# A change to a kernel

A Trainium2 kernel in raw Bass. Each change is traced through the code before it is run; then its result is given, and at the end why.

## The inputs

From the reference program:

~~~python
D_MODEL = 1024
BATCH = 1
SEQ = 256
DEPTH = 2
CHUNK = 64
Q_BLOCK = 128
EPS = 1e-6
ML_HEADS = 4
ML_HD = 256
ML_W = ML_HEADS * ML_HD
ML_CONV = 4
GLA_HEADS = 4
GLA_DK = 64
GLA_DV = 128
GLA_WK = GLA_HEADS * GLA_DK
GLA_W = GLA_HEADS * GLA_DV
GLA_RANK = 16
GLA_TAU = 16.0
DSA_HEADS = 4
DSA_HD = 128
DSA_W = DSA_HEADS * DSA_HD
IDX_HEADS = 8
IDX_DIM = 64
TOPK_MAX = 256
REL_BUCKETS = 32
REL_MAX_DIST = 128
D_MIX = ML_W + GLA_W + DSA_W
COLUMN_LAYOUT = (
    ('ml_q', ML_W), ('ml_k', ML_W), ('ml_v', ML_W), ('ml_o', ML_W), ('ml_z', ML_W),
    ('ml_i', ML_HEADS), ('ml_f', ML_HEADS),
    ('gla_q', GLA_WK), ('gla_k', GLA_WK), ('gla_v', GLA_W), ('gla_a', GLA_RANK), ('gla_r', GLA_W),
    ('dsa_q', DSA_W), ('dsa_k', DSA_W), ('dsa_v', DSA_W), ('dsa_z', DSA_W),
    ('idx_q', IDX_HEADS * IDX_DIM), ('idx_k', IDX_DIM), ('idx_w', IDX_HEADS),
)
N_IN = sum(width for _, width in COLUMN_LAYOUT)
DEPTH_2 = 1
D_FF = 2816
A_HEADS = 8
A_HEAD_DIM = 64
def setup_inputs(seed=0):
    out = dict(first_inputs(seed))
    for name, value in second_inputs(seed + 1).items():
        if name != "x":
            out[name + "_2"] = value
    return out
def setup_inputs(seed=0):
    import zlib
    import numpy as np
    out = dict(_drawn_inputs(seed))
    spreads = {}
    factors = {'ml_conv_b': 6.504,
     'ml_b_i': 64.0,
     'ml_norm_g': 4.247,
     'gla_b_a': 8.0,
     'gla_norm_g': 6.184,
     'dsa_q_g': 8.0,
     'dsa_k_g': 8.0,
     'rel_bias': 3.843,
     'ffn1_norm_2': 3.202,
     'mix_norm_2': 3.166,
     'gmlp_ln_g_2': 8.0,
     'gmlp_ln_b_2': 51.002,
     'gmlp_b_s_2': 4.285,
     'b_gate_2': 8.0,
     'ffn2_norm_2': 3.488}
    for name, (base, spread) in spreads.items():
        noise = np.random.default_rng([zlib.crc32(name.encode()), seed]).standard_normal(out[name].shape)
        drawn = base * np.exp(spread * noise) if base else spread * noise
        out[name] = jnp.asarray(drawn.astype(out[name].dtype))
    for name, factor in factors.items():
        out[name] = (out[name] * factor).astype(out[name].dtype)
    return out
~~~

## The kernel

This version passes the check below. Parts that the changes do not touch are left out, as marked.

~~~python
from contextlib import ExitStack
import numpy as np
import concourse.bass as bass
from concourse import mybir
F32 = mybir.dt.float32
F32R = mybir.dt.float32r
I32 = mybir.dt.int32
ALU = mybir.AluOpType
ACT = mybir.ActivationFunctionType
AX_X = mybir.AxisListType.X
P = 128
D = 1024
T = 256
KT = D // P
LAYERS = 2
EPS = 1e-6
RAW = 5
# ... lines 18 to 28 stand in the diff
MIX_IN_SLOTS, GATE_SLOTS, BRANCH_SLOTS, MIX_OUT_SLOTS = 20, 16, 8, 8
FFN1_AT = LAYERS * LAYER_SLOTS
MIX_AT = FFN1_AT + FFN_SLOTS
# ... lines 32 to 35 left out
def slots_until(r):
    if r < R_GV:
        return r + 1
    if r < R_MQ:
# ... lines 40 to 46 stand in the diff
def m_slots(r):
    return r + 1 if r < 8 else 12 if r < 10 else 16 if r < 12 else r + 5
def m_results_at(p):
    return [r for r in range(32) if m_slots(r) == p + 1]
assert slots_until(R_END - 1) == IN_SLOTS and m_slots(31) == MIX_IN_SLOTS + GATE_SLOTS
# ... lines 52 to 64 left out
C_LEV = 3 * P
C_SEL = C_LEV + (LEVELS - 1) * P
C_CAUS = C_SEL + 4 * P
C_END = C_CAUS + 3 * P
HOT = 384
YS = 4
V_G, V_MG, V_GG, V_DQ, V_DK, V_GAINS = 0, 8, 16, 20, 21, 22
V_CW, V_CB, V_GB, V_BI, V_BF, V_WA = 22, 86, 102, 104, 105, 106
V_END = V_WA + 256
U_F1, U_MIX, U_F2, U_FIN, U_GAINS, U_B = 0, 8, 16, 24, 32, 32
U_END = U_B + 16
# ... lines 76 to 79 left out
N_UPDATES = 4
FINAL = LAYERS + 3
FINAL_AT = (LAYERS + 1) * (KT // 2)
class Steps:
    def __init__(self, eng, sem):
        self.eng, self.sem, self.n = eng, sem, 0
    def __call__(self, ins):
# ... lines 87 to 95 stand in the diff
        def sb(name, shape, dt=F32):
            return ctx.enter_context(nc.sbuf_tensor(name, shape, dt))
        def sem(name):
            return ctx.enter_context(nc.semaphore(name))
        raw = sb("raw", [P, RAW, SLOT])
        ring = sb("ring", [P, RING, 2, SLOT], F32R)
        const = sb("const", [P, C_END])
        par = sb("par", [P, V_END])
        par2 = sb("par2", [P, U_END])
        gains = sb("gains", [P, V_GAINS])
        gains2 = sb("gains2", [P, U_END])
        rb = sb("rb", [32, 4])
# ... lines 108 to 110 left out
        var = sb("var", [P, 1024])
        rms = sb("rms", [P, 1024])
        iw = sb("iw", [P, 2, 8])
        aT = sb("aT", [P, 2, 4])
# ... lines 115 to 132 left out
        ex = sb("ex", [P, 4, T])
# ... lines 134 to 139 left out
        xn = y[:, 0:8, :]
        rows = mq[:, 6, :]
# ... lines 142 to 145 left out
        qe, ke = qke[:, 0, :, :, :], qke[:, 1, :, :, :]
# ... lines 147 to 149 left out
        gate = gat[:, :].rearrange("p (r t) -> p r t", r=6)
        G_I, G_F, G_E, G_CUM, G_M, G_FM = range(6)
        G_LF, G_A = G_F, G_I
# ... lines 153 to 160 left out
        hot = emr[0:32, :, :].rearrange("p a t -> p (a t)")[:, 0:HOT]
        ps = [ctx.enter_context(nc.psum_tensor(f"ps{b}", [P, 512], F32)) for b in range(8)]
        var_ps, rms_ps = ps[7][:, 0:T], ps[7][:, T:2 * T]
        def xn_ps(k):
            return ps[4 + k // 2][:, k % 2 * T:(k % 2 + 1) * T]
        bias_rows = nc.dram_tensor("bias_rows", [4, P, HOT], F32)
# ... lines 167 to 175 stand in the diff
        conv_out conv_e mqk_in ms mp mnum hj hsq hssq hvar hrms
        sum_out x_new ffn_e ffn_h a_ps a_max a_e a_p a_T a_T_ev a_pv a_pv_ev
        at_done wT_in wT_cut ln_in ge_t ge_e ge_done ln_v ln_r vln sg sg_done mo_e merged stored""".split()
        S = {n: sem(n) for n in names}
        slot_in = [sem(f"slot_in{s}") for s in range(RAW)]
        lo = [sem(f"lo{s}") for s in range(RAW)]
        x_in = [sem(f"x_in{c}") for c in range(N_UPDATES)]
        def both(r):
            return r.rearrange("p (o t) -> p o t", o=1).broadcast_to((P, 2, T))
        block = ctx.enter_context(nc.Block())
        @block.sync
        def _(sp):
# ... lines 188 to 203 stand in the diff
                return g
            for g in range(RAW, TOTAL_SLOTS):
                sp.wait_ge(lo[g % RAW], g // RAW)
                fetch(g, stored_at(g))
# ... lines 208 to 215 stand in the diff
        def _(pool):
            def split(p, reg=0, per=0):
                g = p + RING
                if not on_vector(p):
                    pool.wait_ge(S["hi"], reg * per + (g + 1))
                    for a in range(0, SLOT, SLOT // 2):
                        half = slice(a, a + SLOT // 2)
                        last = pool.tensor_tensor(ring[:, g % RING, 1, half], raw[:, g % RAW, half],
# ... lines 224 to 235 stand in the diff
                    pool.tensor_tensor(dec[:, h, 2 * P:3 * P], dec[:, h, 2 * P:3 * P], tri,
                                       ALU.mult).then_inc(S["dec_m"], 1)
# ... lines 238 to 247 left out
                jobs = {31: [(decay_mask, 0)], 33: [(decay_mask, 1)], 35: [(decay_mask, 2)],
# ... lines 249 to 262 left out
            pool.wait_ge(S["par2_in"], 16)
# ... lines 264 to 267 left out
            for g in range(8):
                last = pool.tensor_tensor(wT[:, g, :], wT[:, g, :], tri, ALU.mult)
            last.then_inc(S["wT_cut"], 1)
# ... lines 271 to 287 stand in the diff
                log_and_exp()
                act.wait_ge(ready, count)
                step(act.activation(r, v, ACT.Ln))
                act.activation(r, r, ACT.Exp, scale=-0.5).then_inc(done, 1)
            def root(v, r, ready, count, done):
                act.wait_ge(ready, count)
                act.activation(r, v, ACT.Sqrt).then_inc(done, 1)
            def split(p, reg=0, per=0):
                g = p + RING
                if p >= 0:
                    act.wait_ge(S["slots_used"], reg * per + (p + 1))
                act.wait_ge(slot_in[g % RAW], reg * (16 * per // RAW) + 16 * (g // RAW + 1))
                act.activation(ring[:, g % RING, 0, :], raw[:, g % RAW, :], ACT.Copy).then_inc(S["hi"], 1)
            def squares(n, last=False):
                for b in range(4):
                    act.wait_ge(S["x_new"], n * N_UPDATES + (b + 1))
                    act.activation(ps[3][:, :] if b == 0 and not last else sqs[:, b * 512:(b + 1) * 512],
                                   x[:, 2 * b:2 * b + 2, :].rearrange("p a t -> p (a t)"), ACT.Square)\
                        .then_inc(S["sq"], 1)
            def early(n, g, col, ks=range(KT)):
                for k in ks:
                    if n is None:
                        act.wait_ge(x_in[k // 2], 16)
                    else:
                        act.wait_ge(S["x_new"], n * N_UPDATES + (k // 2 + 1))
                    act.activation(xs[:, k, 0, :], x[:, k, :], ACT.Identity, scale=g[:, col + k:col + k + 1])\
                        .then_inc(S["u_hi"], 1)
            def factor(n):
                inverse_root(n, var_ps, rms[:, 0:T], S["var0"], n + 1, S["rms0"])
            def norm(n, g, col, used):
                for k in range(KT):
                    act.wait_ge(S["x_f"], n * (KT // 2) + (k // 2 + 1))
                    if k < KT - 1:
                        act.wait_ge(S["xs_free"], n * (KT - 1) + (k + 1))
                    else:
# ... lines 323 to 345 stand in the diff
                    act.activation(gate[0:4, G_I, :], rows[0:4, :], ACT.Identity, bias=par[0:4, V_BI:V_BI + 1])
                    act.activation(gate[0:4, G_F, :], rows[32:36, :], ACT.Identity, bias=par[0:4, V_BF:V_BF + 1])
                    act.activation(ga[0:16, :], rows[64:80, :], ACT.Copy)
                    act.activation(iwr[0:8, :], rows[96:104, :], ACT.Copy).then_inc(S["evac"], 1)
                def early_result(r):
                    act.wait_ge(S["early"], it * EARLY + r + 1)
                    act.sem_inc(S["evac"], 1)
                def evacuate(r):
                    act.wait_ge(S["slots_used"], it * LAYER_SLOTS + slots_until(r))
# ... lines 355 to 363 left out
                    elif r < R_MQ:
                        ins = act.activation(dv[:, r - R_DV, :], src[:, :], ACT.Copy)
                    elif r < R_MV:
                        m = r - R_MQ
                        if m >= 2:
                            act.wait_ge(S["mqk_in"], it * 16 + (m - 1))
# ... lines 370 to 382 stand in the diff
                            act.wait_ge(S["mqk_in"], it * 16 + 16)
                        ins = act.activation(ex[:, m % 4, :], src[:, 0:T], ACT.Tanh, scale=0.5)
                    ins.then_inc(S["evac"], 1)
                def gate_softplus():
                    act.wait_ge(S["gatef"], it + 1)
                    step(act.activation(gate[0:4, G_E, :], gate[0:4, G_E, :], ACT.Exp, scale=-1.0))
                    act.activation(gate[0:4, G_E, :], gate[0:4, G_E, :], ACT.Ln, bias=1.0).then_inc(S["gateln"], 1)
                def index_relu(p):
                    if p == 0:
                        act.wait_ge(S["bias_out"], 16)
# ... lines 393 to 398 left out
                def forget_gate():
# ... lines 400 to 429 left out
                def dsa_square(w):
                    act.wait_ge(S["ssq"], it + 1)
                    act.wait_ge(S["evac"], it * R_END + R_DQ + 4 * w + 4)
# ... lines 433 to 435 left out
                def gla_square():
                    act.wait_ge(S["dl"], it * 3 + 3)
                    act.wait_ge(S["gout_ev"], it * 2 + 2)
# ... lines 439 to 445 stand in the diff
                def dsa_root():
                    inverse_root(it, kf[:], qf[:], S["dvar"], it + 1, S["drms"])
                def load_parameters():
                    act.wait_ge(S["mqk_in"], it * 16 + 16)
                    act.dma_start(par[:], d["par"][it + 1]).then_inc(S["par_in"], 16)
                def load_bias():
                    for u, (h0, nh, n, first) in enumerate(((0, 4, P, T - 1), (0, 2, T, P - 1), (2, 2, T, P - 1))):
                        src = bass.AP(bias_rows, h0 * P * HOT + first, [[HOT - 1, P], [P * HOT, nh], [1, n]])
                        act.dma_start(biasm[:, u, :].rearrange("p (h n) -> p h n", h=nh), src)\
                            .then_inc(S["bias_in"], 16)
# ... lines 456 to 475 left out
                def gla_root():
                    inverse_root(it, var[:, :], rms[:, :], S["gvar"], it + 1, S["grms"])
                def silu_tanh(m):
# ... lines 479 to 485 stand in the diff
                def ml_root(g):
                    inverse_root(it, var[:, 0:512], rms[:, 0:512], S["hvar"], it * 2 + g + 1, S["hrms"])
                jobs = {8: [(index_relu, 0)], 9: [(index_relu, 1), (forget_gate,)],
# ... lines 489 to 491 left out
                        25: [(dsa_exp, 0)],
# ... lines 493 to 506 stand in the diff
                split(1, it, LAYER_SLOTS)
                row_results()
                split(2, it, LAYER_SLOTS)
                split(3, it, LAYER_SLOTS)
                norm(it, gains, V_G, it * LAYER_SLOTS + EARLY)
# ... lines 512 to 537 left out
            def ffn(at, n, h_done, last):
                def gate_tanh(f):
                    act.wait_ge(S["ffn_t"], h_done + f + 1)
                    act.activation(ex[:, f % 2, :], ex[:, 2 + f % 2, :], ACT.Tanh, scale=0.5)\
                        .then_inc(S["ffn_e"], 1)
                def product_hi(f):
                    act.wait_ge(S["ffn_h"], h_done + f + 1)
                    act.activation(ys[:, f % YS, 0, :], ca[:, f % 2, :], ACT.Copy).then_inc(S["y_hi"], 1)
# ... lines 546 to 557 left out
                factor(n)
                act.preload_act_table(ACT.Tanh)
# ... lines 560 to 569 stand in the diff
                    act.wait_ge(S["par2_in"], 16)
                    early(n + 1, par2, U_MIX)
                squares(n + 1, last)
# ... lines 573 to 645 left out
            def merged(n):
# ... lines 647 to 649 left out
                act.activation(ys[:, n % YS, 0, :], mq[:, n, :], ACT.Copy).then_inc(S["y_hi"], 1)
# ... lines 651 to 661 left out
            early(4, par2, U_F2)
# ... lines 663 to 669 stand in the diff
        @block.vector
        def _(dve):
            step = Steps(dve, S["dve_steps"])
            tt, ts, stt = dve.tensor_tensor, dve.tensor_scalar, dve.scalar_tensor_tensor
            def flat(ap):
                return ap.rearrange("p a t -> p (a t)")
            def refine(v, r):
                step(tt(v, v, r, ALU.mult))
                step(tt(v, v, r, ALU.mult))
                step(stt(r, v, -3.0, r, ALU.add, ALU.mult))
            def mean_square(dst, src, n, done):
                ts(dst, src, 1.0 / n, EPS, ALU.mult, ALU.add).then_inc(done, 1)
            def split(p, reg=0, per=0):
                g = p + RING
                if on_vector(p):
                    dve.wait_ge(S["hi"], reg * per + (g + 1))
                    tt(ring[:, g % RING, 1, :], raw[:, g % RAW, :], ring[:, g % RING, 0, :].bitcast(F32),
                       ALU.subtract).then_inc(lo[g % RAW], 1)
            def early_lo(n, g, col, first=False):
                for k in range(KT):
                    dve.wait_ge(S["u_hi"], n * KT + (k + 1))
                    if first and k % 2 == 0:
                        dve.wait_ge(x_in[k // 2], 16)
                        dve.sem_inc(S["x_new"], 1)
# ... lines 694 to 703 left out
            def factor(n, copy=False):
                dve.wait_ge(S["ssq"], n + 1)
                mean_square(var_ps, ps[4][:, 0:T], D, S["var0"])
                dve.wait_ge(S["rms0"], n + 1)
                v, r = var_ps, rms[:, 0:T]
                step(tt(v, v, r, ALU.mult))
                step(tt(v, v, r, ALU.mult))
                if copy:
                    stt(rms_ps, v, -3.0, r, ALU.add, ALU.mult)
                step(stt(r, v, -3.0, r, ALU.add, ALU.mult))
# ... lines 714 to 717 left out
            def normed(n, pair):
# ... lines 719 to 721 left out
                else:
                    dve.wait_ge(S["x_f"], n * N_UPDATES + 3)
                    for k in range(6, 8):
                        ins = tt(xn_ps(k), x[:, k, :], rms_ps, ALU.mult)
                ins.then_inc(S["x_f"], 1)
            def norm_lo(n, g, col):
                for k in range(KT):
                    dve.wait_ge(S["x_hi"], n * KT + (k // 2 * 2 + 2))
                    stt(xs[:, k, 1, :], xn_ps(k), g[:, col + k:col + k + 1], xs[:, k, 0, :].bitcast(F32),
                        ALU.mult, ALU.subtract).then_inc(S["x_lo"], 1)
            def split_y(src, at, count):
                dve.wait_ge(S["y_hi"], count)
                tt(ys[:, at, 1, :], src, ys[:, at, 0, :].bitcast(F32), ALU.subtract).then_inc(S["y_lo"], 1)
            def update_x(n, slots, by):
                for b in range(4):
# ... lines 737 to 741 left out
                    ins = stt(dst, ps[4 + b][:, :], by, dst, ALU.mult, ALU.add)
# ... lines 743 to 761 stand in the diff
                    step(stt(gains[:, V_DK:V_DK + 1], par[:, V_DK:V_DK + 1], -0.5, par[:, V_DQ:V_DQ + 1],
                             ALU.mult, ALU.mult))
                def evacuated(r):
                    dve.wait_ge(S["evac"], it * R_END + r + 1)
                def gate_abs():
                    evacuated(0)
                    stt(gate[0:4, G_E, :], gate[0:4, G_F, :], -1.0, gate[0:4, G_F, :], ALU.mult, ALU.max).then_inc(S["gatef"], 1)
                def gate_scan():
                    dve.wait_ge(S["gateln"], it + 1)
# ... lines 771 to 773 left out
                    tt(gate[0:4, G_A, :], gate[0:4, G_I, :], gate[0:4, G_CUM, :], ALU.subtract).then_inc(S["arow"], 1)
                    dve.wait_ge(S["arow"], it * 3 + 1)
                    dve.tensor_tensor_scan(gate[0:4, G_M, :], gate[0:4, G_A, :], gate[0:4, G_A, :], 0.0,
                                           ALU.max, ALU.max).then_inc(S["arow"], 1)
                    dve.wait_ge(S["arow"], it * 3 + 2)
# ... lines 779 to 788 stand in the diff
                        dve.wait_ge(S["idx_relu"], it * 8 + h + 1)
# ... lines 790 to 800 left out
                def forget_abs():
                    dve.wait_ge(S["gl_x"], it + 1)
                    stt(gs[:, 1, :], gs[:, 0, :], -1.0, gs[:, 0, :], ALU.mult, ALU.max).then_inc(S["gl_abs"], 1)
# ... lines 804 to 899 left out
                def dsa_scale(u):
# ... lines 901 to 905 left out
                    r = lsum[:, c:c + nh].rearrange("p (h o) -> p h o", o=1).broadcast_to((P, nh, n))
                    tt(L, L, r, ALU.mult).then_inc(S["dl_p"], 1)
                def gla_mean():
# ... lines 909 to 918 stand in the diff
                def convolve(m):
                    evacuated(R_MQ + m)
                    w = par[:, V_CW + 4 * m:V_CW + 4 * m + 4]
                    dst = ca[:, m % 2, :]
                    bank = ps[(R_MQ + m) % 4]
                    for j in range(3):
# ... lines 925 to 927 left out
                        if j == 0:
                            ins.then_inc(S["tap"], 1)
                            if m:
                                conv_silu(m - 1)
                            dve.wait_ge(S["tap"], it * 16 + (m + 1))
# ... lines 933 to 935 left out
                def conv_silu(m):
                    dve.wait_ge(S["conv_e"], it * 16 + m + 1)
                    dst = mq[:, m, :] if m < 8 else mk[:, m - 8, :]
                    stt(dst, ex[:, m % 4, :], 1.0, ca[:, m % 2, :], ALU.add, ALU.mult).then_inc(S["mqk_in"], 1)
# ... lines 940 to 944 left out
                def ml_divide(h):
# ... lines 946 to 952 left out
                def ml_mean(g):
                    dve.wait_ge(S["hssq"], it * 2 + g + 1)
                    mean_square(var[:, 0:512], ps[7][:, :], 4 * 2 * P, S["hvar"])
                def ml_norm(g):
                    dve.wait_ge(S["hrms"], it * 2 + g + 1)
                    refine(var[:, 0:512], rms[:, 0:512])
                    for i in range(4):
                        k = 4 * g + i
                        ins = stt(y[:, 8 + k, :], y[:, 8 + k, :], gains[:, V_MG + k:V_MG + k + 1],
                                  rms[:, i // 2 * T:(i // 2 + 1) * T], ALU.mult, ALU.mult)
                    step(ins)
                def output_gate(r):
# ... lines 965 to 982 stand in the diff
                        17: [(level_distance, 1), (dsa_norm,)],
                        18: [(top, 1)], 19: [(top, 1)],
# ... lines 985 to 995 stand in the diff
                def early_result(r):
                    dve.wait_ge(S["slots_used"], it * LAYER_SLOTS + (r + 1))
                    if r == 0:
                        times_factor(rows[0:104, :], 0, 1.0)
                    elif r < R_IQ:
                        times_factor(ik[:], r, 1.0)
                    else:
                        times_factor(iq[:, r - R_IQ, :], r % 4, 0.125)
# ... lines 1004 to 1006 left out
                for c in range(N_UPDATES):
                    normed(it, c)
                for r in range(2, 4):
                    early_result(r)
                norm_lo(it, gains, V_G)
                gate_abs()
# ... lines 1013 to 1020 stand in the diff
                        convolve(p - MQ_SLOT)
# ... lines 1022 to 1028 stand in the diff
                    split(p, it, LAYER_SLOTS)
                dve.wait_ge(S["par_in"], it * 16 + 32)
                step(ts(gains[:, V_G:V_MG], par[:, V_G:V_MG], -0.5, None, ALU.mult))
                for i in range(OUT_SLOTS):
                    if i < OUT_SLOTS - 1:
                        split(IN_SLOTS + i, it, LAYER_SLOTS)
# ... lines 1035 to 1040 left out
            def ffn(at, n, h_done, y_done, last):
                def gate(f, slot):
                    dve.wait_ge(S["slots_used"], slot + 1)
                    stt(ex[:, 2 + f % 2, :], ps[2 * (f % 2)][:, 0:T], -0.5, rms[:, 0:T], ALU.mult, ALU.mult)\
                        .then_inc(S["ffn_t"], 1)
                def up(f, slot):
                    dve.wait_ge(S["slots_used"], slot + 1)
                    stt(ca[:, f % 2, :], ps[2 * (f % 2) + 1][:, 0:T], -0.5, rms[:, 0:T], ALU.mult, ALU.mult)\
                        .then_inc(S["ffn_u"], 1)
                def up_gate(f):
                    dve.wait_ge(S["ffn_u"], h_done + f + 1)
# ... lines 1052 to 1069 left out
                    product_lo(f)
                    next_split(p + 2)
# ... lines 1072 to 1084 stand in the diff
                if not last:
                    early_lo(n + 1, par2, U_MIX)
# ... lines 1087 to 1161 left out
            def early_result(r):
                dve.wait_ge(S["slots_used"], MIX_AT + r + 1)
                times_factor(dqk[:, r, :], r % 4, 0.125 if r < 4 else 1.0)
# ... lines 1165 to 1181 left out
            dve.wait_ge(S["evac"], LAYERS * R_END + 32)
# ... lines 1183 to 1199 left out
            update_x(3, FFN2_AT, 0.5)
            early_lo(4, par2, U_F2)
# ... lines 1202 to 1213 stand in the diff
            mm = pe.matmul
            def sum_squares(n):
                pe.wait_ge(S["sq_sum"], n + 1)
                for c in range(2):
                    last = mm(ps[4][:, 0:T], ones, sqs[:, c * T:(c + 1) * T], start=(c == 0), stop=(c == 1))
                last.then_inc(S["ssq"], 1)
            PARTS = ((0, 0), (0, 1), (1, 0))
            def tile_product(bank, half, slot, rhs, ks=range(KT), at=0, ready=None, freed=False):
# ... lines 1222 to 1224 left out
                for i, (k, wp, xp) in enumerate(order):
# ... lines 1226 to 1230 left out
                    if freed and (wp, xp) == PARTS[-1] and k < KT - 1:
                        last.then_inc(S["xs_free"], 1)
# ... lines 1233 to 1275 left out
            def early_ready(n):
                def ready(k, part):
                    if part == 0:
                        pe.wait_ge(S["u_hi"], n * KT + (k + 1))
                    else:
                        pe.wait_ge(S["u_lo"], n * KT + (k + 1))
                return ready
            def norm_ready(n):
                def ready(k, part):
                    if part == 0:
                        pe.wait_ge(S["x_hi"], n * KT + (k + 1))
                    else:
                        pe.wait_ge(S["x_lo"], n * KT + (k + 1))
# ... lines 1289 to 1322 stand in the diff
                        pe.wait_ge(S["gateT_ev"], it + 1)
                        pe.wait_ge(S["arow"], it * 3 + 3)
                    else:
                        pe.wait_ge(S["emr_in"], it * 4 + h)
                        pe.wait_ge(S["dec_d"], it * 4 + h)
                    sel = const[0:4, C_SEL + h * P:C_SEL + (h + 1) * P]
                    mm(ps[6][:, 0:T], sel, gate[0:4, G_M, :], start=True, stop=True)
                    mm(ps[6][:, T:2 * T], sel, gate[0:4, G_FM, :], start=True, stop=True)\
                        .then_inc(S["rows"], 1)
                def index_logits(p):
# ... lines 1333 to 1341 left out
                def forget_gate():
# ... lines 1343 to 1361 left out
                def level(lv):
# ... lines 1363 to 1371 left out
                    for tt in range(2) if lv < LEVELS else (0,):
                        for pr in range(2):
# ... lines 1374 to 1379 left out
                            for e in range(2):
                                rows = slice(64 * e, 64 * e + 64)
# ... lines 1382 to 1463 left out
                def ml_squares(g):
# ... lines 1465 to 1467 left out
                    sq = mq[:, 4 * g:4 * g + 4, :].rearrange("p (h c) t -> p h c t", h=2)
                    for c in range(2):
# ... lines 1470 to 1477 stand in the diff
                        24: [(dsa_logits, 0)], 25: [(dsa_logits, 1)], 27: [(dsa_logits, 2)],
# ... lines 1479 to 1485 left out
                for p in range(IN_SLOTS):
# ... lines 1487 to 1494 left out
                    else:
# ... lines 1496 to 1500 left out
                                         freed=(r == EARLY - 1)).then_inc(S["slots_used"], 1)
                        if r == 1:
# ... lines 1503 to 1509 stand in the diff
                pe.wait_ge(S["hvar"], it * 2 + 2)
                for i in range(OUT_SLOTS):
                    arrived(IN_SLOTS + i)
                    pe.wait_ge(S["y_lo"], it * OUT_SLOTS + (i + 1))
# ... lines 1514 to 1516 left out
            def ffn(at, n, h_done, y_done):
# ... lines 1518 to 1523 left out
                for f in range(2, FFN_TILES):
                    slot = at + 4 + 3 * (f - 2)
                    if f == 2:
                        pe.wait_ge(S["ffn_t"], h_done + 1)
                    else:
                        pe.wait_ge(S["y_lo"], y_done + f - 1)
# ... lines 1530 to 1547 left out
            def scores2(h):
                rows = slice(64 * (h % 2), 64 * (h % 2) + 64)
# ... lines 1550 to 1683 left out
def layer_weights(w, wo):
# ... lines 1685 to 1687 left out
    c, at = {}, 0
# ... lines 1689 to 1691 left out
    rows = np.zeros((D, P), np.float32)
# ... lines 1693 to 1703 left out
def kernel(**a):
# ... lines 1705 to 1715 left out
    both = in_tiles(np.concatenate([a["w_branch_attn_2"][0], a["w_branch_gmlp_2"][0]], 0))
# ... lines 1717 to 1721 left out
    par = np.zeros((LAYERS + 1, P, V_END), np.float32)
# ... lines 1723 to 1751 left out
~~~

## The check

Each version is built for the chip and then run in the instruction-level simulator with its race detector on. The run must end, and the outputs must be finite and agree with the reference within bounds. A version can fail by a data race, a semaphore race, a deadlock, NaN or inf, wrong values, a read of memory that it has not written, or a refusal by the build. The simulator fills memory that was never written with NaN and refuses most reads of bytes that still belong to an earlier tile.

## Change 1, to the kernel above

~~~diff
--- before.py
+++ after.py
@@ -18,11 +18,12 @@
 RING = 5
 SLOT = 1024
 R_IK, R_IQ, R_DQ, R_GQ, R_GK, R_GV, R_DV = 1, 2, 6, 14, 16, 18, 20
-R_MQ, R_MV, R_GR, R_DZ, R_MO, R_MZ, R_END = 22, 38, 42, 46, 50, 58, 66
+R_MQ, R_MV, R_DZ, R_GR, R_MO, R_MZ, R_END = 22, 38, 42, 46, 50, 58, 66
 MQ_SLOT = 26
-GATED = R_END - R_GR
+GATED = R_END - R_DZ
 IN_SLOTS, OUT_SLOTS = 74, 16
 EARLY, M_EARLY = 6, 8
+AWAKE = 3
 LAYER_SLOTS = IN_SLOTS + OUT_SLOTS
 FFN_TILES = 2816 // P
 FFN_SLOTS = 3 * FFN_TILES
@@ -40,7 +41,7 @@
         return 22 if r < R_DV else 26
     if r < R_MV:
         return r + 5
-    return (46 if r < R_MV + 2 else 50) if r < R_GR else r + 9
+    return (46 if r < R_MV + 2 else 50) if r < R_DZ else r + 9
 VALUE_SLOTS = {slots_until(r) - 4 + q: (r, q) for r in (R_GV, R_DV, R_MV, R_MV + 2) for q in range(4)}
 def results_at(p):
     return [r for r in range(R_END) if slots_until(r) == p + 1]
@@ -87,9 +88,6 @@
         self.n += 1
         ins.then_inc(self.sem, 1)
         self.eng.wait_ge(self.sem, self.n)
-    def restart(self):
-        self.eng.sem_clear(self.sem)
-        self.n = 0
 def build(nc, d, out):
     ctx = ExitStack()
     with ctx:
@@ -167,9 +165,9 @@
         ident = const[:, C_ID:C_ID + P]
         ones = const[:, C_ONE:C_ONE + P]
         tri = const[:, C_TRI:C_TRI + P]
-        names = """const_in par_in par2_in rb_in bias_ps bias_sb bias_out bias_in pads hi y_hi y_lo x_f x_hi b_hi b_lo kdiag kspread rest_in tap
+        names = """g_in const_in par_in par2_in rb_in bias_ps bias_sb bias_out bias_in pads hi y_hi y_lo x_f x_hi b_hi b_lo kdiag kspread rest_in tap
         dve_steps act_steps pool_steps slots_used evac gated
-        sq ssq var0 rms0 u_hi u_lo early xs_free sq_sum rms_last last_f x_g ffn_t ffn_u x_lo gatef gateln arow gateT gateT_ev rows dec_d dec_e dec_m emr_in
+        sq ssq var0 rms0 u_hi u_lo early xs_free sq_sum rms_last last_f x_g ffn_t ffn_u x_lo gatef gateln arow gateT gateT_ev iwT iwT_ev rows dec_d dec_e dec_m emr_in
         gl_ps gl_x gl_abs gl_ln gl_cum lev_d lev_e lev_q lev_k lev_ps lev_ev levx_ev
         gout gout_ev gsq gssq gvar grms idx_ps idx_relu idx_used pen
         dsq dssq dvar drms dqk_in dl_ps dl dl_max dl_e dl_p dT dT_ev dpv dpv_ev
@@ -188,16 +186,18 @@
             def fetch(g, slot):
                 sp.dma_start(raw[:, g % RAW, :], d["w"][slot]).then_inc(slot_in[g % RAW], 16)
             fetch(0, 0)
-            for c in range(2):
-                sp.dma_start(x[:, 2 * c:2 * c + 2, :], d["x"][:, 2 * c:2 * c + 2, :]).then_inc(x_in[c], 16)
+            sp.dma_start(x[:, 0:2, :], d["x"][:, 0:2, :]).then_inc(x_in[0], 16)
             fetch(1, 1)
-            for c in range(2, N_UPDATES):
+            for c in range(1, N_UPDATES):
                 sp.dma_start(x[:, 2 * c:2 * c + 2, :], d["x"][:, 2 * c:2 * c + 2, :]).then_inc(x_in[c], 16)
             for g in range(2, RAW):
                 fetch(g, g)
             sp.dma_start(const[:, C_LEV:], d["const"][:, C_LEV:]).then_inc(S["rest_in"], 16)
             sp.dma_start(par2[:], d["par2"]).then_inc(S["par2_in"], 16)
             def stored_at(g):
+                if g < FFN1_AT:
+                    p = g % LAYER_SLOTS
+                    return g + 4 if 50 <= p < 54 else g - 4 if 54 <= p < 58 else g
                 for at in (FFN1_AT, FFN2_AT):
                     if at + 4 <= g < at + FFN_SLOTS - 2:
                         return g + (1, 1, -2)[(g - at - 4) % 3]
@@ -208,8 +208,10 @@
             for k in range(0, KT, 2):
                 if k < KT - 2:
                     sp.wait_ge(S["x_f"], FINAL_AT + k // 2 + 1)
+                    if k == KT - 4:
+                        sp.wait_ge(S["last_f"], 1)
                 else:
-                    sp.wait_ge(S["last_f"], 1)
+                    sp.wait_ge(S["last_f"], 2)
                 sp.dma_start(out[:, k:k + 2, :], xn[:, k:k + 2, :]).then_inc(S["stored"], 16)
             sp.wait_ge(S["stored"], 16 * (KT // 2))
         @block.gpsimd
@@ -224,12 +226,10 @@
                                                   ring[:, g % RING, 0, half].bitcast(F32), ALU.subtract)
                     last.then_inc(lo[g % RAW], 1)
             pool.memset(ke[:, :, :, :].rearrange("p b a t -> p (b a t)"), 0.0).then_inc(S["pads"], 1)
+            for p in range(-RING + 1, 0):
+                split(p)
             pool.wait_ge(S["const_in"], 16)
-            pool.wait_ge(S["par_in"], 16)
-            split(-RING + 1)
-            for p in range(-RING + 2, 0):
-                split(p)
-            with pool.Fori(0, LAYERS) as it:
+            for it in range(LAYERS):
                 def decay_mask(h):
                     pool.wait_ge(S["dec_e"], it * 4 + h + 1)
                     pool.tensor_tensor(dec[:, h, 0:P], dec[:, h, 0:P], tri, ALU.mult)
@@ -271,17 +271,16 @@
             for p in range(MIX_AT + 12, FFN2_AT):
                 split(p)
             ffn(FFN2_AT)
-            pool.wait_ge(S["x_g"], 2)
+            pool.wait_ge(S["x_g"], 3)
             pool.wait_ge(S["rms_last"], 1)
+            pool.tensor_tensor(xn[:, KT - 3, :], xn[:, KT - 3, :], rms[:, 0:T], ALU.mult).then_inc(S["last_f"], 1)
             pool.tensor_tensor(xn[:, KT - 2:KT, :], xn[:, KT - 2:KT, :], both(rms[:, 0:T]), ALU.mult)\
                 .then_inc(S["last_f"], 1)
         @block.scalar
         def _(act):
             step = Steps(act, S["act_steps"])
-            act.dma_start(rb[:], d["rel"]).then_inc(S["rb_in"], 16)
-            act.dma_start(hot, d["hot"]).then_inc(S["rb_in"], 16)
-            act.dma_start(par[:], d["par"][0]).then_inc(S["par_in"], 16)
-            act.dma_start(const[:, 0:C_LEV], d["const"][:, 0:C_LEV]).then_inc(S["const_in"], 16)
+            act.preload_act_table_set("natural_log_exp_and_others")
+            act.dma_start(par[:, V_G:V_MG], d["par"][0][:, V_G:V_MG]).then_inc(S["g_in"], 16)
             def log_and_exp():
                 act.preload_act_table_set("natural_log_exp_and_others")
             def inverse_root(n, v, r, ready, count, done):
@@ -323,23 +322,26 @@
                         act.wait_ge(S["slots_used"], used)
                     act.activation(xs[:, k, 0, :], xn_ps(k), ACT.Identity, scale=g[:, col + k:col + k + 1])\
                         .then_inc(S["x_hi"], 1)
-            act.wait_ge(S["par_in"], 16)
+            act.wait_ge(S["g_in"], 16)
             split(-RING)
-            early(None, par, V_G, range(4))
+            act.dma_start(const[:, 0:C_LEV], d["const"][:, 0:C_LEV]).then_inc(S["const_in"], 16)
+            early(None, par, V_G, range(2))
             split(-RING + 1)
-            early(None, par, V_G, range(4, KT))
+            act.dma_start(rb[:], d["rel"]).then_inc(S["rb_in"], 16)
+            act.dma_start(hot, d["hot"]).then_inc(S["rb_in"], 16)
+            act.dma_start(par[:, V_MG:], d["par"][0][:, V_MG:]).then_inc(S["par_in"], 16)
+            early(None, par, V_G, range(2, KT))
             split(-RING + 2)
+            squares(0)
+            split(-RING + 3)
             for h in range(4):
                 act.wait_ge(S["bias_ps"], h + 1)
                 act.activation(relu4[:, h, :], ps[4 + h][:, 0:HOT], ACT.Copy).then_inc(S["bias_sb"], 1)
-            split(-RING + 3)
-            squares(0)
             act.wait_ge(S["bias_sb"], 4)
             act.dma_start(bias_rows.ap().rearrange("h p n -> p h n"), relu4).then_inc(S["bias_out"], 16)
             for p in range(-RING + 4, 0):
                 split(p)
-            with act.Fori(0, LAYERS) as it:
-                step.restart()
+            for it in range(LAYERS):
                 act.wait_ge(S["par_in"], it * 16 + 16)
                 def row_results():
                     act.wait_ge(S["early"], it * EARLY + 1)
@@ -370,13 +372,13 @@
                         ins = act.activation(ca[:, m % 2, :], src[:, 0:T], ACT.Identity,
                                              scale=par[:, V_CW + 4 * m + 3:V_CW + 4 * m + 4],
                                              bias=par[:, V_CB + m:V_CB + m + 1])
-                    elif r < R_GR:
+                    elif r < R_DZ:
                         m = r - R_MV
                         if m == 0:
                             act.wait_ge(S["lev_ps"], it * (LEVELS + 1) + LEVELS + 1)
                         ins = act.activation(mv[:, m % 2, m // 2 * 512:(m // 2 + 1) * 512], src[:, :], ACT.Copy)
                     else:
-                        m = r - R_GR
+                        m = r - R_DZ
                         if m >= 4:
                             act.wait_ge(S["gated"], it * GATED + m - 3)
                         else:
@@ -439,7 +441,7 @@
                     act.activation(sqs[:, 0:1024], y[:, 0:4, :].rearrange("p a t -> p (a t)"), ACT.Square)\
                         .then_inc(S["gsq"], 1)
                 def ml_square(g):
-                    act.wait_ge(S["gated"], it * GATED + (R_MO - R_GR + 4 * g + 4))
+                    act.wait_ge(S["gated"], it * GATED + (R_MO - R_DZ + 4 * g + 4))
                     act.activation(mq[:, 4 * g:4 * g + 4, :].rearrange("p a t -> p (a t)"),
                                    y[:, 8 + 4 * g:12 + 4 * g, :].rearrange("p a t -> p (a t)"), ACT.Square)\
                         .then_inc(S["hsq"], 1)
@@ -479,7 +481,7 @@
                     act.wait_ge(S["conv_out"], it * 16 + m + 1)
                     act.activation(ex[:, m % 4, :], ca[:, m % 2, :], ACT.Tanh, scale=0.5).then_inc(S["conv_e"], 1)
                 def y_tile(i):
-                    act.wait_ge(S["gated"], it * GATED + (8 if i >= 4 else i + 1) if i < 8 else it * GATED + (i + 9))
+                    act.wait_ge(S["gated"], it * GATED + (i + 5 if i < 4 else i - 3 if i < 8 else i + 9))
                     if i >= YS:
                         act.wait_ge(S["slots_used"], it * LAYER_SLOTS + (IN_SLOTS + i - YS + 1))
                     act.activation(ys[:, i % YS, 0, :], y[:, i, :], ACT.Copy).then_inc(S["y_hi"], 1)
@@ -493,14 +495,14 @@
                         26: [(dsa_exp, 1), (across,)], 28: [(gla_outs,), (dsa_exp, 2)],
                         29: [(dsa_turned, 0)], 30: [(dsa_turned, 1)], 31: [(dsa_turned, 2), (gla_root,)],
                         33: [(dsa_out, 0)], 35: [(dsa_out, 1)],
-                        50: [(load_parameters,)], 56: [(y_tile, 0)], 57: [(y_tile, 1)], 58: [(y_tile, 2)], 59: [(y_tile, 3)],
+                        50: [(load_parameters,)], 60: [(y_tile, 0)], 61: [(y_tile, 1)], 62: [(y_tile, 2)], 63: [(y_tile, 3)],
                         65: [(ml_root, 0)], 69: [(ml_root, 1)]}
                 for lv in range(1, LEVELS + 1):
                     jobs.setdefault(16 + lv, []).insert(0, (level_exp, lv))
                 jobs.setdefault(10, []).append((dsa_square, 0))
                 jobs[13].insert(0, (dsa_square, 1))
                 jobs[28].append((gla_square,))
-                jobs[62] = [(ml_square, 0)]
+                jobs[62].append((ml_square, 0))
                 jobs[66] = [(ml_square, 1)]
                 split(0, it, LAYER_SLOTS)
                 factor(it)
@@ -560,10 +562,10 @@
                 split(at + 1)
                 gate_tanh(0)
                 gate_tanh(1)
+                split(at + 2)
+                split(at + 3)
                 product_hi(0)
                 product_hi(1)
-                split(at + 2)
-                split(at + 3)
                 for f in range(2, FFN_TILES):
                     tile(f)
                 if not last:
@@ -663,7 +665,7 @@
             squares(4)
             split(FFN2_AT - 1)
             ffn(FFN2_AT, 4, FFN_TILES, True)
-            for k in range(KT - 2, KT):
+            for k in range(KT - 3, KT):
                 act.activation(xn[:, k, :], x[:, k, :], ACT.Identity, scale=gains2[:, U_FIN + k:U_FIN + k + 1])\
                     .then_inc(S["x_g"], 1)
             factor(FINAL)
@@ -743,19 +745,19 @@
                     ins.then_inc(S["x_new"], 1)
                 dve.wait_ge(S["x_new"], n * N_UPDATES + 2 * N_UPDATES)
             dve.wait_ge(S["pads"], 1)
-            dve.wait_ge(S["par_in"], 16)
+            dve.wait_ge(S["g_in"], 16)
             step(ts(gains[:, V_G:V_MG], par[:, V_G:V_MG], -0.5, None, ALU.mult))
             split(-RING)
             early_lo(0, par, V_G, True)
             split(-RING + 3)
             add_squares(0)
-            dve.wait_ge(S["const_in"], 16)
             dve.wait_ge(S["par2_in"], 16)
             ts(gains2[:, 0:U_GAINS], par2[:, 0:U_GAINS], -0.5, None, ALU.mult)
             ts(gains2[:, U_B:U_END], par2[:, U_B:U_END], 0.5, None, ALU.mult)
             dve.wait_ge(S["rest_in"], 16)
-            with dve.Fori(0, LAYERS) as it:
-                step.restart()
+            dve.wait_ge(S["const_in"], 16)
+            dve.wait_ge(S["par_in"], 16)
+            for it in range(LAYERS):
                 def layer_gains():
                     for a, b, by in ((V_MG, V_GG, -0.125), (V_GG, V_DQ, -0.25)):
                         ts(gains[:, a:b], par[:, a:b], by, None, ALU.mult)
@@ -779,10 +781,14 @@
                     tt(gate[0:4, G_FM, :], gate[0:4, G_CUM, :], gate[0:4, G_M, :], ALU.add).then_inc(S["arow"], 1)
                 def gate_columns():
                     dve.wait_ge(S["gateT"], it + 1)
-                    dve.tensor_copy(aT[:, :, :], ps[6][:, 0:8].rearrange("p (t h) -> p t h", t=2))
+                    dve.tensor_copy(aT[:, :, :], ps[6][:, 0:8].rearrange("p (t h) -> p t h", t=2))\
+                        .then_inc(S["gateT_ev"], 1)
+                    dve.wait_ge(S["gateT_ev"], it + 1)
+                def index_columns():
+                    dve.wait_ge(S["iwT"], it + 1)
                     ts(iw[:, :, :], ps[6][:, 8:24].rearrange("p (t h) -> p t h", t=2), 8.0 ** -0.5, None,
-                       ALU.mult).then_inc(S["gateT_ev"], 1)
-                    dve.wait_ge(S["gateT_ev"], it + 1)
+                       ALU.mult).then_inc(S["iwT_ev"], 1)
+                    dve.wait_ge(S["iwT_ev"], it + 1)
                 def index_sum(p):
                     for e in range(2):
                         h = 2 * p + e
@@ -909,10 +915,10 @@
                     dve.wait_ge(S["gssq"], it + 1)
                     ts(var[:, 0:512], ps[6][:, :], 1.0 / P, EPS, ALU.mult, ALU.add)
                     mean_square(var[:, 512:1024], ps[7][:, :], P, S["gvar"])
-                def gla_norm():
+                def gla_norm(c):
                     dve.wait_ge(S["grms"], it + 1)
-                    refine(var[:, :], rms[:, :])
-                    for h in range(4):
+                    refine(var[:, c * 512:(c + 1) * 512], rms[:, c * 512:(c + 1) * 512])
+                    for h in range(2 * c, 2 * c + 2):
                         ins = stt(y[:, h, :], y[:, h, :], gains[:, V_GG + h:V_GG + h + 1],
                                   rms[:, h * T:(h + 1) * T], ALU.mult, ALU.mult)
                     step(ins)
@@ -965,18 +971,18 @@
                     evacuated(r)
                     if r == R_DZ:
                         dve.wait_ge(S["dpv_ev"], it * 2 + 2)
-                    e = ex[:, (r - R_GR) % 4, :]
+                    e = ex[:, (r - R_DZ) % 4, :]
                     if R_MO <= r < R_MZ:
                         i = 8 + r - R_MO
                         ins = stt(y[:, i, :], e, 1.0, y[:, i, :], ALU.add, ALU.mult)
                     else:
-                        i = r - R_GR if r < R_MO else 8 + r - R_MZ
+                        i = 4 + r - R_DZ if r < R_GR else r - R_GR if r < R_MO else 8 + r - R_MZ
                         step(stt(e, e, 1.0, ps[r % 4][:, 0:T], ALU.add, ALU.mult))
                         ins = tt(y[:, i, :], y[:, i, :], e, ALU.mult)
                     ins.then_inc(S["gated"], 1)
                 def y_tile(i):
                     split_y(y[:, i, :], i % YS, it * OUT_SLOTS + (i + 1))
-                jobs = {9: [(gate_columns,), (index_sum, 0)], 10: [(index_sum, 1), (forget_abs,)], 11: [(index_sum, 2)],
+                jobs = {8: [(index_columns,)], 9: [(index_sum, 0)], 10: [(index_sum, 1), (forget_abs,), (gate_columns,)], 11: [(index_sum, 2)],
                         12: [(decay, 0), (index_sum, 3), (bar,)],
                         13: [(decay, 1), (top, 1)], 14: [(decay, 2), (dsa_mean,), (top, 1)],
                         15: [(decay, 3), (top, 1), (dsa_factors,)], 16: [(top, 1), (forget_scan,)],
@@ -985,11 +991,11 @@
                         20: [(top, 1)], 21: [(top, 1)], 22: [(penalty,)],
                         24: [(dsa_logit, 0)], 25: [(dsa_logit, 1)], 26: [(dsa_scale, 0)],
                         27: [(dsa_scale, 1), (dsa_logit, 2)], 29: [(dsa_scale, 2)],
-                        30: [(gla_mean,)], 32: [(gla_norm,)],
+                        30: [(gla_mean,)], 43: [(gla_norm, 0)], 48: [(gla_norm, 1)],
                         44: [(ml_weight, 0)], 45: [(ml_weight, 1)], 46: [(ml_divide, 0)],
                         47: [(ml_weight, 2), (ml_divide, 1)], 49: [(ml_weight, 3)], 51: [(ml_divide, 2)],
-                        53: [(ml_divide, 3)], 56: [(y_tile, 0)], 57: [(y_tile, 1)], 58: [(y_tile, 2)],
-                        59: [(y_tile, 3)], 64: [(ml_mean, 0)], 65: [(ml_norm, 0)],
+                        53: [(ml_divide, 3)], 60: [(y_tile, 0)], 61: [(y_tile, 1)], 62: [(y_tile, 2)],
+                        63: [(y_tile, 3)], 64: [(ml_mean, 0)], 65: [(ml_norm, 0)],
                         68: [(ml_mean, 1)], 69: [(ml_norm, 1)]}
                 for lv in range(LEVELS):
                     jobs.setdefault(18 + lv, []).insert(0, (level, lv))
@@ -1013,8 +1019,8 @@
                 for p in range(EARLY):
                     split(p, it, LAYER_SLOTS)
                 early_result(4)
+                early_result(5)
                 gate_scan()
-                early_result(5)
                 layer_gains()
                 for p in range(EARLY, IN_SLOTS):
                     if 0 <= p - MQ_SLOT < 16:
@@ -1022,7 +1028,7 @@
                     if p - MQ_SLOT == 16:
                         conv_silu(15)
                     for r in results_at(p):
-                        if r >= R_GR:
+                        if r >= R_DZ:
                             output_gate(r)
                     for job, *which in jobs.get(p, ()):
                         job(*which)
@@ -1072,13 +1078,16 @@
                 factor(n)
                 for f in range(2):
                     gate(f, at + 2 * f)
+                    if f:
+                        split(at)
+                        split(at + 1)
                     up(f, at + 2 * f + 1)
                 for f in range(2):
                     up_gate(f)
                     product(f)
                     product_lo(f)
-                for p in range(at, at + 4):
-                    split(p)
+                split(at + 2)
+                split(at + 3)
                 for f in range(2, FFN_TILES):
                     tile(f)
                 update_x(n, at + FFN_SLOTS, 0.25)
@@ -1202,12 +1211,11 @@
             add_squares(4)
             split(FFN2_AT - 1)
             ffn(FFN2_AT, 4, FFN_TILES, y_done + KT, True)
-            factor(FINAL)
+            factor(FINAL, True)
             dve.sem_inc(S["rms_last"], 1)
-            for k in range(KT - 2):
-                ins = stt(xn[:, k, :], x[:, k, :], gains2[:, U_FIN + k:U_FIN + k + 1], rms[:, 0:T],
-                          ALU.mult, ALU.mult)
-                if k % 2:
+            for k in range(KT - 3):
+                ins = stt(xn[:, k, :], x[:, k, :], gains2[:, U_FIN + k:U_FIN + k + 1], rms_ps, ALU.mult, ALU.mult)
+                if k % 2 or k == KT - 4:
                     ins.then_inc(S["x_f"], 1)
         @block.tensor
         def _(pe):
@@ -1289,34 +1297,44 @@
                 return ready
             def xs_part(k, part):
                 return xs[:, k, part, :]
-            pe.wait_ge(S["rb_in"], 32)
-            for h in range(4):
-                mm(ps[4 + h][:, 0:HOT], rb[:, h:h + 1].broadcast_to((32, P)), hot,
-                   start=True, stop=True).then_inc(S["bias_ps"], 1)
-            pe.wait_ge(S["const_in"], 16)
-            with pe.Fori(0, LAYERS) as it:
+            def bias_product():
+                pe.wait_ge(S["rb_in"], 32)
+                for h in range(4):
+                    mm(ps[4 + h][:, 0:HOT], rb[:, h:h + 1].broadcast_to((32, P)), hot,
+                       start=True, stop=True).then_inc(S["bias_ps"], 1)
+            def keep_awake(count):
+                zeros = ke[:, :, :, :].rearrange("p b a t -> p (b a t)")
+                pe.wait_ge(S["pads"], 1)
+                for _ in range(count):
+                    mm(ps[3][:, :], zeros[:, 0:P], zeros[:, 0:512], start=True, stop=True)
+            keep_awake(AWAKE)
+            for it in range(LAYERS):
                 def arrived(j):
                     pe.wait_ge(lo[j % RAW], it * (LAYER_SLOTS // RAW) + (j // RAW + 1))
                 def evacuated(r):
                     pe.wait_ge(S["evac"], it * R_END + r + 1)
                 def bank_free(r):
-                    if r - 4 >= R_GR:
-                        pe.wait_ge(S["gated"], it * GATED + r - 4 - R_GR + 1)
+                    if r - 4 >= R_DZ:
+                        pe.wait_ge(S["gated"], it * GATED + r - 4 - R_DZ + 1)
                     elif R_MQ <= r - 4 < R_MV:
                         pe.wait_ge(S["conv_out"], it * 16 + r - 4 - R_MQ + 1)
                     elif r - 4 >= EARLY:
                         evacuated(r - 4)
                     elif r >= 4:
                         pe.wait_ge(S["early"], it * EARLY + r - 4 + 1)
-                def gate_columns():
-                    pe.wait_ge(S["arow"], it * 3 + 1)
+                def index_columns():
+                    evacuated(0)
                     pe.wait_ge(S["rest_in"], 16)
-                    for tt in range(2):
-                        mm(ps[6][:, 4 * tt:4 * tt + 4], gate[0:4, G_A, tt * P:(tt + 1) * P],
-                           ident[0:4, 0:4], start=True, stop=True)
                     for tt in range(2):
                         last = mm(ps[6][:, 8 + 8 * tt:16 + 8 * tt], iwr[0:8, tt * P:(tt + 1) * P],
                                   ident[0:8, 0:8], start=True, stop=True)
+                    last.then_inc(S["iwT"], 1)
+                def gate_columns():
+                    pe.wait_ge(S["arow"], it * 3 + 1)
+                    pe.wait_ge(S["iwT_ev"], it + 1)
+                    for tt in range(2):
+                        last = mm(ps[6][:, 4 * tt:4 * tt + 4], gate[0:4, G_A, tt * P:(tt + 1) * P],
+                                  ident[0:4, 0:4], start=True, stop=True)
                     last.then_inc(S["gateT"], 1)
                 def spread_rows(h):
                     if h == 0:
@@ -1470,8 +1488,8 @@
                         last = mm(ps[7][:, :].rearrange("p (h t) -> p h t", h=2), ones, sq[:, :, c, :],
                                   start=(c == 0), stop=(c == 1))
                     last.then_inc(S["hssq"], 1)
-                jobs = {8: [(index_logits, 0), (gate_columns,)],
-                        9: [(index_logits, 1), (forget_gate,)],
+                jobs = {8: [(index_columns,), (index_logits, 0)],
+                        9: [(index_logits, 1), (forget_gate,), (gate_columns,)],
                         10: [(index_logits, 2)], 11: [(index_logits, 3)],
                         12: [(spread_rows, 0)], 13: [(spread_rows, 1)],
                         14: [(spread_rows, 2), (dsa_squares,)], 15: [(spread_rows, 3)], 17: [(dsa_spread,)],
@@ -1503,7 +1521,10 @@
                             arrived(0)
                             first_two((0, 0), (1, 1), xs_part, early_ready(it),
                                       lambda: pe.wait_ge(S["hi"], it * LAYER_SLOTS + 2), lambda: arrived(1))
-                            pe.wait_ge(S["bias_sb"], 4)
+                            if it == 0:
+                                bias_product()
+                                pe.wait_ge(S["bias_sb"], 4)
+                                pe.wait_ge(S["const_in"], 16)
                             sum_squares(it)
                     for job, *which in jobs.get(p, ()):
                         job(*which)
~~~

### Trace

1. The diff, in order:
   - Constants: R_DZ and R_GR swap to 42 and 46; GATED starts at R_DZ; AWAKE = 3.
   - `restart` is removed, and `Fori` becomes a Python `range(LAYERS)` on pool, ACT, DVE and PE.
   - New semaphores: g_in, iwT, iwT_ev.
   - SP: x load order, `stored_at` swap of slots 50-57, last-store waits.
   - Pool: splits no longer wait par_in; the tail takes xn tile 5 as well.
   - ACT: par load is cut in two; squares(0) moves ahead of the bias evacuation; y_tile moves to 60-63; FFN split order; three x_g tiles.
   - DVE: g_in wait, index_columns split out (ps[6]), gla_norm in halves at 43 and 48, FFN split order, final product from rms_ps.
   - PE: bias_product moves after the first two tiles; keep_awake writes ps[3]; index_columns and gate_columns are separated.

2. Does the swap keep weights and results paired? `g + 4 if 50 <= p < 54 else g - 4 if 54 <= p < 58`: slot 50 now fetches what was stored at 54. R_DZ = 42 is consumed at slots_until 51, so p = 50; R_GR = 46 is at p = 54. In output_gate r = 42 gives i = 4, r = 46 gives i = 0, r = 50 gives i = 8. The gated counts are 1..4 for y 4..7 and 5..8 for y 0..3. ACT waits i + 5 for i = 0..3 (5..8) and i - 3 for i = 4..7 (1..4). These agree.

3. Is gla_norm finished before y 0..3 are gated? Halves run at DVE p = 43 and 48, gating of GR begins at p = 54 on the same queue, and `step(ins)` waits. rms from gla_root (ACT p = 31) must survive to p = 48; the printed ml_root write comes at p = 65. Unprinted users of rms in between cannot be judged.

4. Index and gate columns. PE p = 8: `evacuated(0)`, writes ps[6] columns 8:24, increments iwT. DVE p = 8 waits iwT, reads, increments iwT_ev. PE p = 9 waits arow and `iwT_ev`, writes columns 0:8, increments gateT; DVE p = 10 reads. PE and DVE take turns on ps[6]. Earlier readers of ps[6] as xn_ps(4), xn_ps(5) are norm and norm_lo; the PE waits x_hi and x_lo for all k in its normed tiles before p = 8. No cycle: gate_scan precedes the DVE loop. forget_gate's bank on the PE is left out.

5. Par halves. DVE's `gains[:, V_G:V_MG]` and ACT's early read only V_G:V_MG and wait g_in 16; the rest waits par_in 16 before the loops. One par_in increment of 16 in layer 0, then `load_parameters` gives 32, matching `it * 16 + 32`. Closed.

6. Start-up deadlock? PE takes the first two tiles (u_hi, u_lo, lo, hi), then bias_product on rb_in 32, then waits bias_sb 4. ACT does early, split(-RING+2), squares(0), split(-RING+3), then waits bias_ps. squares(0) waits x_new 1..4, given by DVE early_lo after u_hi and x_in. hi >= 2 is met by the first two ACT splits. No printed wait loops back.

7. FFN order. ACT splits at, at+1, then gate_tanh 0 and 1, then splits at+2, at+3, then product_hi. DVE's split(at+1) sits after gate(1); its hi value comes from ACT ahead of gate_tanh. ACT's split(at+3) waits slots_used at+4, which PE reaches on slots already split. DVE's split(at+3) follows product_lo, after ACT issued its half. Closed.

8. Tail. DVE makes xn 0..4 and increments x_f at k = 1, 3, 4: three. SP waits +1, +2, then +3 with last_f 1, then last_f 2. Pool waits x_g 3 and makes tile 5, then tiles 6 and 7. Pool reads rms in SBUF, never rms_ps. DVE's stt takes x from SBUF and one tensor from PSUM, and the Trainium skill allows one PSUM input. Closed.

9. Step counters. Without restart `self.n` keeps rising over both layers, as the unrolled code needs; the waits follow the same counter. Closed.

10. keep_awake. `mm(ps[3][:, :], zeros[:, 0:P], zeros[:, 0:512], start=True, stop=True)` three times, after `pe.wait_ge(S["pads"], 1)`. The zeros are the pool's memset, so they are written. No matmul increments anything. Who else touches ps[3] early? `act.activation(ps[3][:, :] if b == 0 and not last else sqs[...]` in squares(0): last is False, so b = 0 writes all of ps[3].

11. Is that ACT write ordered after the three matmuls? ACT's waits up to it: g_in 16 (its own DMA), slot_in for slots 0, 1 and 2 (SP DMAs issued up front; `slots_used` is waited only for p >= 0), x_in 0..3 (SP), and x_new >= 1. x_new 1 comes from `dve.sem_inc(S["x_new"], 1)` in early_lo(0, ..., True). Before that DVE waits pads (pool), g_in, hi (ACT), u_hi (ACT), x_in. The pool's splits -4, -3 and -1 wait hi only. None of these originates on the PE.

12. Does the opposite order exist, PE waiting for ACT? keep_awake waits pads alone, first on the PE queue. So neither order is enforced. Before the change squares(0) stood behind `act.wait_ge(S["bias_ps"], h + 1)`, a PE increment; the diff moves squares(0) ahead of that wait. Even the first real PE increment comes after keep_awake and is not yet waited by ACT.

13. Could it be harmless by timing? The matmuls probably finish before x arrives, but that is only timing. If pads came late, a zero product would overwrite the squares. The Trainium skill states that engines run independently, and that a TensorE write and a ScalarE write in one bank and quadrant at once are a PSUM_COLLISION. Both accesses cover the full bank on all quadrants. The later r = 3 tile on ps[3] follows sum_squares' `sq_sum` wait, so that pair is ordered.

14. Weighing. Gating, gate columns, parameters, FFN order and tail close on printed lines. The one fault found is the write-write pair on ps[3] between keep_awake on the PE and squares(0) on ACT, with no semaphore path between them. It is at the very start of the run, ahead of anything else. The forecast is a data race; the remaining doubt is whether the detector goes by ordering or by overlap in time.

Verdict before the run: it fails with a data race (chance of passing: 17 in 100).

### Result

The version failed with a data race.

~~~text
PsumBankConflict: PSUM bank conflict (core 0): Activation WRITE(ps3) and the earlier PE WRITE(ps3) both use PSUM bank 3, partitions 0-31, and nothing orders them: the earlier instruction is PE instruction #3 and engine Activation is only synchronized with PE instructions through #0.
Prior Instruction I-6592 :  PE Matmult out=[dt.float32@ps3_set:[[512, 128], [1, 512]]] in=[dt.float32@qke_set+1024:[[2048, 128], [1, 512]], dt.float32@qke_set+1024:[[2048, 128], [1, 128]]] start_tensor_calc=True stop_tensor_calc=True tile_size=(128, 128) tile_position=(0, 0) 
Current Instruction I-1658 : ACT Activation wait:S[x_new]>=1 out=[dt.float32@ps3_set:[[512, 128], [1, 512]]] in=[dt.float32@x_set:[[2048, 128], [1, 512]], 0, 1, 0] func=ActivationFunctionType.Square  update:S[sq]++1
  Fil
~~~

## Trying a fix

Step 11 found it: PE #3 is `keep_awake`'s last matmul into `ps3`; the Activation is `squares(0)`, whose `x_new` wait leads to no PE increment past #0. The matmuls need a bank outside ACT's reach: `ps[4]`, which ACT reads only after `bias_ps`.

~~~diff
--- before.py
+++ after.py
@@ -1307,5 +1307,5 @@
                 pe.wait_ge(S["pads"], 1)
                 for _ in range(count):
-                    mm(ps[3][:, :], zeros[:, 0:P], zeros[:, 0:512], start=True, stop=True)
+                    mm(ps[4][:, :], zeros[:, 0:P], zeros[:, 0:512], start=True, stop=True)
             keep_awake(AWAKE)
             for it in range(LAYERS):
~~~

The next printed user of `ps[4]` is `bias_product` on the same PE queue, with `start=True`; ACT reads the bank behind `bias_ps`, and `sum_squares` follows `bias_sb`. No count and no allocation changes, and `squares(0)` keeps its early place. The risk is a second fault in parts the first one hid: the left-out users of `rms` between the halves of `gla_norm`, or the bank of `forget_gate`. The printed orderings around them close, so a pass is more likely. Chance of passing: 77 in 100.

The patched version passed the check.

The run confirms that the race on `ps[3]` is gone and that nothing else in this version fails the check; the patched version was not run on a chip. The patch cures the fault: ACT's first access to `ps[4]` waits for a matmul behind the dummies. It gives up nothing of the change. Another place to mend is an increment on the last dummy matmul, with an ACT wait before `squares(0)`, which would tie ACT to the PE.

## Why change 1 failed

The deciding rule is in the message and the Trainium skill alike: two engines on one PSUM bank and quadrant must be ordered. Before the change ACT reached `squares(0)` only behind its `bias_ps` waits.

On a chip nothing enforces the order either, and an overlap would be a collision. But `pads` also gates the DVE chain behind ACT's write, so the matmuls get a head start; whether they ever overlap is not run.

The trace in hindsight. The forecast was right. Steps 10 to 12 decided it. Step 13 is false in "If pads came late, a zero product would overwrite the squares": DVE waits `pads` before it raises `x_new`, as step 11 itself lists, so a late `pads` delays the squares as well; only a PE that lags after `pads` would do it. The result settles the doubt in step 14: the detector goes by ordering, as "nothing orders them" shows. The rest of `rms` use in step 3 and the bank of `forget_gate` in step 4 rested on left-out lines; the patched version keeps both and passes.

To carry over. When dummy matmuls without an increment are added and another engine's work is moved ahead of its wait on the PE, check that the first foreign access to the dummy bank is still ordered against them: directly or through other engines, it follows an increment on the last dummy, on a later matmul or on a PE drain behind it, or the dummies wait for it.
